# A change to a kernel

A Trainium2 kernel in Tile for eight cores. Each change is traced through the code before it is run; then its result is given, and at the end why.

## The inputs

From the reference program:

~~~python
D_MODEL = 1024
BATCH = 1
SEQ = 512
DEPTH = 2
HEAD_DIM = 64
A_HEADS = 8
A_KV_HEADS = 2
B_GROUPS = ((128, 1), (512, 4), (2048, 16))
B_HEADS_PER_GROUP = 4
B_HEADS = len(B_GROUPS) * B_HEADS_PER_GROUP
GRID_W = 64
ROPE_THETA = 10000.0
Q_BLOCK = 128
N_EXPERTS = 16
N_GROUPS = 4
EXPERTS_PER_GROUP = N_EXPERTS // N_GROUPS
TOP_K = 2
D_EXPERT = 256
LN_EPS = 1e-5
RMS_EPS = 1e-6
DN_ALPHA = (2.0 * DEPTH) ** 0.25
DN_BETA = (8.0 * DEPTH) ** -0.25
A_Q = A_HEADS * HEAD_DIM
A_KV = A_KV_HEADS * HEAD_DIM
B_W = B_HEADS * HEAD_DIM
B_OUT = B_HEADS_PER_GROUP * HEAD_DIM
N_IN = A_Q + 2 * A_KV + 3 * B_W + 2 * D_MODEL
IN_SPLITS = (A_Q, A_Q + A_KV, A_Q + 2 * A_KV, A_Q + 2 * A_KV + B_W,
             A_Q + 2 * A_KV + 2 * B_W, A_Q + 2 * A_KV + 3 * B_W)
kernel_name = "hybrid_gqa_dilated_moe_encoder"
_drawn_inputs = setup_float32
def setup_float32(seed: int = 0) -> dict:
    key = jax.random.key(0)
    ks = jax.random.split(key, 24)
    f32 = jnp.float32
    n = lambda k, shape, sc: jax.random.normal(k, shape, f32) * sc
    d = D_MODEL
    return {
        "x": n(ks[0], (BATCH, SEQ, d), 1.0),
        "c": n(ks[1], (BATCH, d), 1.0),
        "w_ada": n(ks[2], (DEPTH, d, 6 * d), 0.5 * d ** -0.5),
        "b_ada": n(ks[3], (DEPTH, 6 * d), 0.02),
        "w_in": n(ks[4], (DEPTH, d, N_IN), d ** -0.5),
        "q_norm_g": 1.0 + n(ks[5], (DEPTH, HEAD_DIM), 0.02),
        "k_norm_g": 1.0 + n(ks[6], (DEPTH, HEAD_DIM), 0.02),
        "w_branch_a": n(ks[7], (DEPTH, A_Q, d), A_Q ** -0.5),
        "w_branch_b": n(ks[8], (DEPTH, B_OUT, d), B_OUT ** -0.5),
        "w_out": n(ks[9], (DEPTH, d, d), DN_BETA * d ** -0.5),
        "ln1_g": 1.0 + n(ks[10], (DEPTH, d), 0.02),
        "ln1_b": n(ks[11], (DEPTH, d), 0.02),
        "w_router": n(ks[12], (d, N_EXPERTS), d ** -0.5),
        "router_bias": n(ks[13], (N_EXPERTS,), 0.01),
        "w_exp_gate": n(ks[14], (DEPTH, N_EXPERTS, d, D_EXPERT), d ** -0.5),
        "w_exp_up": n(ks[15], (DEPTH, N_EXPERTS, d, D_EXPERT), d ** -0.5),
        "w_exp_down": n(ks[16], (DEPTH, N_EXPERTS, D_EXPERT, d), DN_BETA * D_EXPERT ** -0.5),
        "ln2_g": 1.0 + n(ks[17], (DEPTH, d), 0.02),
        "ln2_b": n(ks[18], (DEPTH, d), 0.02),
    }
def setup_float32(seed=0):
    import zlib
    import numpy as np
    out = dict(_drawn_inputs(seed))
    spreads = {}
    factors = {'b_ada': 4.042, 'q_norm_g': 25.739, 'k_norm_g': 25.245, 'router_bias': 3.338}
    for name, (base, spread) in spreads.items():
        noise = np.random.default_rng([zlib.crc32(name.encode()), seed]).standard_normal(out[name].shape)
        drawn = base * np.exp(spread * noise) if base else spread * noise
        out[name] = __import__('jax').numpy.asarray(drawn.astype(out[name].dtype))
    for name, factor in factors.items():
        out[name] = (out[name] * factor).astype(out[name].dtype)
    return out
def setup_inputs():
    return {k: jnp.asarray(v).astype(jnp.bfloat16) for k, v in setup_float32(0).items()}
~~~

## The kernel

This version passes the check below. Parts that the changes do not touch are left out, as marked.

~~~python
import numpy as np
import ml_dtypes
import concourse.bass as bass
from concourse import mybir
BF = mybir.dt.bfloat16
F32 = mybir.dt.float32
ALU = mybir.AluOpType
ACTF = mybir.ActivationFunctionType
AX = mybir.AxisListType
G = [list(range(8))]
ALPHA = float((2.0 * 2) ** 0.25)
LN_EPS = 1e-5
RMS_EPS = 1e-6
def input_shard_spec():
    return {}
def _consts():
    bf = ml_dtypes.bfloat16
    ident = np.eye(128, dtype=np.float32).astype(bf)
    r = np.arange(4)[None, :]
    m = np.arange(128)[:, None]
    t = 4 * m + r
    row = (t // 64).astype(np.float32)
# ... lines 23 to 27 left out
    sgn = np.tile(np.array([-1.0, 1.0], np.float32), 32)
    sin = sin * sgn
    scale = np.array([1.0, 8.0], np.float32)[None, None, :, None]
    rope = np.stack([cos[:, :, None, :] * scale, sin[:, :, None, :] * scale], 1)
    rope = rope.astype(np.float32)
    BIG = 1e30
# ... lines 34 to 57 left out
def kernel(tc, ins, outs):
# ... lines 59 to 67 left out
    pidv = nc.vector.partition_id()
    V, S, P_, T, SY = nc.vector, nc.scalar, nc.gpsimd, nc.tensor, nc.sync
    import contextlib
    with contextlib.ExitStack() as es:
# ... lines 72 to 75 left out
        def psA(dt=F32, shape=(128, 512)):
            return pp.tile(list(shape), dt, tag="psA", bufs=4, name="psA")
        def psB(dt=F32, shape=(128, 512)):
            return pp.tile(list(shape), dt, tag="psB", bufs=4, name="psB")
        NV = 8 + 96 + 64
        vec0 = cp.tile([104, 128], BF, name="vec0")
        vec1 = cp.tile([64, 128], BF, name="vec1")
        ident = cp.tile([128, 128], BF, name="ident")
# ... lines 84 to 86 left out
        wa0 = ap.tile([128, 8, 256], BF, tag="actt", bufs=1, name="wa0")
        w_ada = ins["w_ada"]
        SY.dma_start(out=wa0[:], in_=w_ada[0][:, bass.ds(pid * 256, 256)].rearrange("(k p) n -> p k n", p=128))
        xo = ap.tile([64, 1024], BF, tag="xo", bufs=1, name="xo")
        SY.dma_start(out=xo[:], in_=ins["x"][0].rearrange("(h i r) d -> h r i d", h=2, r=4)
                     [bass.ds(pid % 2, 1), bass.ds(pid // 2, 1)].rearrange("a b i d -> (a b i) d"))
        for i, nm in enumerate(["ln1_g", "ln1_b", "ln2_g", "ln2_b"]):
            SY.dma_start(out=vec1[16 * i:16 * i + 16, :], in_=ins[nm][:, :].rearrange("l (k p) -> (l k) p", p=128))
        w_in = ins["w_in"]
        W = [dict(), dict()]
        def load_qkv(l):
            d = W[l]
            d["tok"] = wp.tile([128, 8, 384], BF, tag="wtok", bufs=1, name="wtok")
            d["ft"] = wp.tile([128, 8, 384], BF, tag="wft", bufs=1, name="wft")
# ... lines 101 to 112 left out
        def load_gate(l):
            d = W[l]
            d["gt"] = wp.tile([128, 8, 256], BF, tag="wgt", bufs=1, name="wgt")
            src = w_in[l].rearrange("(k p) n -> p k n", p=128)
            for i in range(2):
                SY.dma_start(out=d["gt"][:, :, 128 * i:128 * i + 128], in_=src[:, :, bass.ds(pid * 128 + (3072 + 1024 * i), 128)])
        def load_out(l):
            d = W[l]
            d["pa"] = wp.tile([128, 4, 1024], BF, tag="wpa", bufs=1, name="wpa")
            d["pb"] = wp.tile([128, 4, 1024], BF, tag="wpb", bufs=1, name="wpb")
            d["wo"] = wp.tile([128, 8, 1024], BF, tag="wo", bufs=1, name="wo")
            SY.dma_start(out=d["pa"][:], in_=ins["w_branch_a"][l].rearrange("(p q) n -> p q n", q=4))
            for h in range(2):
                SY.dma_start(out=d["pb"][64 * h:64 * h + 64], in_=ins["w_branch_b"][l].rearrange("(p q) n -> p q n", q=4))
            wsrc = ins["w_out"][l].rearrange("(k p) n -> p k n", p=128)
            for h in range(4):
                SY.dma_start(out=d["wo"][:, 2 * h:2 * h + 2], in_=wsrc[:, 2 * h:2 * h + 2])
        def load_moe(l):
            d = W[l]
            d["wg"] = wp.tile([128, 2, 8, 256], BF, tag="wg", bufs=1, name="wg")
            d["wu"] = wp.tile([128, 2, 8, 256], BF, tag="wu", bufs=1, name="wu")
            d["wd"] = wp.tile([128, 2, 2, 1024], BF, tag="wd", bufs=1, name="wd")
            for e in range(2):
                for nm, key in (("w_exp_gate", "wg"), ("w_exp_up", "wu")):
                    SY.dma_start(out=d[key][:, e], in_=ins[nm][l][bass.ds(pid * 2 + e, 1)].rearrange("a (k p) n -> p (a k) n", p=128))
            for e in range(2):
                SY.dma_start(out=d["wd"][:, e], in_=ins["w_exp_down"][l][bass.ds(pid * 2 + e, 1)].rearrange("a (k p) n -> p (a k) n", p=128))
        load_qkv(0)
        load_gate(0)
        wr = cp.tile([128, 8, 16], BF, name="wr")
        rb = cp.tile([64, 16], BF, name="rb")
        sel = cp.tile([16, 256], BF, name="sel")
        slp = cp.tile([128, 3], F32, name="slp")
        rope = ap.tile([128, 2, 4, 2, 64], F32, tag="ys", bufs=2, name="rope")
        dtab = ap.tile([128, 2, 768], BF, tag="yr", bufs=2, name="dtab")
# ... lines 148 to 153 left out
        gqk = cp.tile([128, 2, 2, 64], BF, name="gqk")
        for l in range(2):
            for i, nm in enumerate(["q_norm_g", "k_norm_g"]):
                SY.dma_start(out=gqk[:, l, i, :], in_=ins[nm][l].unsqueeze(0).to_broadcast([128, 64]))
        wa1 = wp.tile([128, 8, 512], BF, tag="wg", bufs=1, name="wa1")
        SY.dma_start(out=wa1[:], in_=w_ada[0][:, bass.ds(pid * 512 + 2048, 512)].rearrange("(k p) n -> p k n", p=128))
        load_out(0)
        wa2 = wp.tile([128, 8, 768], BF, name="wa2")
        SY.dma_start(out=wa2[:], in_=w_ada[1][:, bass.ds(pid * 768, 768)].rearrange("(k p) n -> p k n", p=128))
        load_moe(0)
        onesm = cp.tile([128, 128], BF, name="onesm")
        V.memset(onesm[:], 1.0 / 1024)
        mhalf = cp.tile([128, 64], F32, name="mhalf")
        P_.memset(mhalf[:], -0.5)
        ct = cp.tile([8, 128], F32, name="ct")
        cth = cp.tile([8, 128], F32, name="cth")
        S.activation(cth[:], vec0[0:8, :], ACTF.Tanh, scale=0.5)
        V.scalar_tensor_tensor(ct[:], cth[:], 1.0, vec0[0:8, :], op0=ALU.add, op1=ALU.mult)
        V.tensor_scalar(vec0[0:8, :], ct[:], 0.5, None, op0=ALU.mult)
        pv0 = psB(BF, (128, 104))
        T.transpose(pv0[:], vec0[:], ident[0:104, 0:104])
        vT0 = cp.tile([128, 104], BF, name="vT0")
        V.tensor_copy(vT0[:], pv0[:])
        pv1 = psB(BF, (128, 64))
        T.transpose(pv1[:], vec1[:], ident[0:64, 0:64])
        lnv = cp.tile([128, 4, 2, 8], F32, name="lnv")
        V.tensor_copy(lnv[:], pv1[:].rearrange("p (a l k) -> p a l k", a=4, l=2))
        mod = cp.tile([128, 2, 48], F32, name="mod")
        def mod_part(wt, ncol, dst, bias, name):
            pm = psB(F32, (128, ncol))
            for c in range(ncol):
                for k in range(8):
                    T.matmul(pm[:, c:c + 1], lhsT=wt[:, k, c * 128:(c + 1) * 128], rhs=vT0[:, k:k + 1], start=(k == 0), stop=(k == 7))
            ms = cp.tile([128, ncol], F32, name="ms" + name)
            V.tensor_copy(ms[:], pm[:])
            mr = cp.tile([128, 8, ncol], F32, name="mr" + name)
            with tc.collective(replica_groups=G, shared_outs=[mr[:]], sems=1) as cc:
                inc = cc.remote_dma_broadcast_einops(mr[:], ms[:], remote_sem=cc.sems[0], repeat="R p f -> S p R f")
                cc.wait_inc(cc.sems[0], inc, acquire=[mr[:]])
            V.tensor_tensor(dst, mr[:].rearrange("p r n -> p (r n)"), bias, op=ALU.add)
        mod_part(wa0, 2, mod[:, 0, 0:16], vT0[:, 8:24], "a")
        sc1p = cp.tile([128, 2, 2, 8], F32, name="sc1p")
        V.tensor_scalar(sc1p[:, 0, 0, :], mod[:, 0, 8:16], 1.0, None, op0=ALU.add)
        xT = ap.tile([128, 8, 64], F32, tag="xT", bufs=2, name="xT")
        px = psA(BF, (128, 8, 64))
        for k in range(8):
            T.transpose(px[:, k, :], xo[:, k * 128:(k + 1) * 128], ident[0:64, 0:64])
        V.tensor_copy(xT[:], px[:])
        def bk(v):
            return v.unsqueeze(2).to_broadcast([128, 8, 64])
        def bt(v):
            return v.unsqueeze(1).to_broadcast([128, 8, 64])
        def layer_norm(t, dst):
            st = ap.tile([128, 8, 2, 64], BF, tag="st", bufs=1, name="st")
            S.activation(st[:, :, 0, :], t[:], ACTF.Copy)
            S.activation(st[:, :, 1, :], t[:], ACTF.Square)
            ps = psB(F32, (128, 128))
            for k in range(8):
                T.matmul(ps[:], lhsT=onesm[:], rhs=st[:, k].rearrange("p a t -> p (a t)"), start=(k == 0), stop=(k == 7))
            sm = ap.tile([128, 4, 64], F32, tag="sm", bufs=2, name="sm")
            V.tensor_copy(sm[:, 0, :], ps[:, 0:64])
            V.tensor_tensor(sm[:, 1, :], sm[:, 0, :], sm[:, 0, :], op=ALU.mult)
            V.tensor_tensor(sm[:, 2, :], ps[:, 64:128], sm[:, 1, :], op=ALU.subtract)
            V.tensor_scalar(sm[:, 2, :], sm[:, 2, :], 0.0, LN_EPS, op0=ALU.max, op1=ALU.add)
            S.activation(sm[:, 2, :], sm[:, 2, :], ACTF.Sqrt)
            V.reciprocal(sm[:, 3, :], sm[:, 2, :])
            V.tensor_tensor(dst[:], t[:], bt(sm[:, 0, :]), op=ALU.subtract)
            V.tensor_tensor(dst[:], dst[:], bt(sm[:, 3, :]), op=ALU.mult)
        def modulate(n, l, which, h):
            tmp = ap.tile([128, 8, 64], F32, tag="tmpa", bufs=1, name="tmpa")
            V.tensor_tensor(tmp[:], n[:], bk(sc1p[:, l, which, :]), op=ALU.mult)
            o = 0 if which == 0 else 24
            V.tensor_tensor(h, tmp[:], bk(mod[:, l, o:o + 8]), op=ALU.add)
        bias = cp.tile([128, 2, 768], F32, name="bias")
        for g, (a, b) in enumerate(((0, 512), (512, 640), (640, 768))):
            P_.tensor_scalar(bias[:, :, a:b], dtab[:, :, a:b], slp[:, g:g + 1], None, op0=ALU.mult)
        ropel = cp.tile([128, 2, 2, 4, 2, 64], F32, name="ropel")
        for l in range(2):
            for i in range(2):
                gv = gqk[:, l, i, :]
                P_.tensor_tensor(ropel[:, l, 0, :, i, :], rope[:, 0, :, i, :], gv.unsqueeze(1).to_broadcast([128, 4, 64]), op=ALU.mult)
                for par in range(2):
                    P_.tensor_tensor(ropel[:, l, 1, :, i, par::2], rope[:, 1, :, i, par::2],
                                     gv[:, 1 - par::2].unsqueeze(1).to_broadcast([128, 4, 32]), op=ALU.mult)
        sendT = ap.tile([128, 512], BF, name="sendT")
        V.memset(sendT[:], 0.0)
        for l in range(2):
            d = W[l]
            n0 = ap.tile([128, 8, 64], F32, tag="n0", bufs=2, name="n0")
            layer_norm(xT, n0)
            hown_t = ap.tile([128, 8, 64], BF, tag="hs", bufs=2, name="hs")
            modulate(n0, l, 0, hown_t[:])
            hT = ap.tile([128, 8, 8, 64], BF, tag="hT", bufs=1, name="hT")
# ... lines 247 to 249 left out
            if l == 0:
                mod_part(wa1, 4, mod[:, 0, 16:48], vT0[:, 24:56], "b")
                V.tensor_scalar(sc1p[:, 0, 1, :], mod[:, 0, 32:40], 1.0, None, op0=ALU.add)
            hTf = hT[:].rearrange("p k r t -> p k (r t)")
            hw = ap.tile([128, 8, 256], BF, tag="hw", bufs=1, name="hw")
            V.tensor_copy(hw[:], hTf[:, :, bass.ds((pidv // 4) * 256, 256)])
            qk_sb = ap.tile([128, 4, 128], BF, tag="qk_sb", bufs=1, name="qk_sb")
            vtok = ap.tile([128, 4, 128], BF, tag="vtok", bufs=1, name="vtok")
            tok, ft = d["tok"], d["ft"]
            for hf in range(2):
                pA = psA(F32, (128, 2, 256))
                for i in range(2):
                    r = 2 * hf + i
                    for k in range(8):
                        T.matmul(pA[:, i, :], lhsT=hTf[:, k, r * 128:(r + 1) * 128], rhs=tok[:, k, 0:256], start=(k == 0), stop=(k == 7))
                S.activation(vtok[:, 2 * hf:2 * hf + 2, :], pA[:, :, 128:256], ACTF.Copy)
                sq = ap.tile([128, 2, 128], F32, tag="sq", bufs=2, name="sq")
                S.activation(sq[:], pA[:, :, 0:128], ACTF.Square)
                ss = ap.tile([128, 4], F32, tag="ss", bufs=2, name="ss")
                V.reduce_sum(ss[:], sq[:].rearrange("p i (q e) -> p (i q) e", e=64), axis=AX.X)
                P_.tensor_scalar(ss[:], ss[:], 64 * RMS_EPS, None, op0=ALU.add)
                rs = ap.tile([128, 4], F32, tag="rs", bufs=2, name="rs")
                P_.tensor_tensor(rs[:], ss[:], mhalf[:, 0:4], op=ALU.pow)
                t1 = ap.tile([128, 2, 128], F32, tag="t1", bufs=2, name="t1")
                t2 = ap.tile([128, 2, 128], F32, tag="t2", bufs=2, name="t2")
                C = ropel[:, l, 0, 2 * hf:2 * hf + 2].rearrange("p i q e -> p i (q e)")
                Sn = ropel[:, l, 1, 2 * hf:2 * hf + 2].rearrange("p i q e -> p i (q e)")
                V.tensor_tensor(t1[:], pA[:, :, 0:128], C, op=ALU.mult)
                for par in range(2):
                    V.tensor_tensor(t2[:, :, par::2], pA[:, :, 1 - par:128:2], Sn[:, :, par::2], op=ALU.mult)
                P_.tensor_tensor(t1[:], t1[:], t2[:], op=ALU.add)
                V.tensor_tensor(qk_sb[:, 2 * hf:2 * hf + 2, :].rearrange("p i (q e) -> p (i q) e", e=64),
                                t1[:].rearrange("p i (q e) -> p (i q) e", e=64),
                                rs[:].unsqueeze(2).to_broadcast([128, 4, 64]), op=ALU.mult)
            pV = psA(F32, (128, 2, 128))
            for i in range(2):
                for k in range(8):
                    T.matmul(pV[:, i, :], lhsT=hw[:, k, i * 128:(i + 1) * 128], rhs=tok[:, k, 256:384], start=(k == 0), stop=(k == 7))
            v12 = ap.tile([128, 2, 128], BF, tag="v12", bufs=1, name="v12")
            S.activation(v12[:], pV[:], ACTF.Copy)
            q01 = ap.tile([128, 256], BF, tag="q01", bufs=1, name="q01")
            q2 = ap.tile([64, 256], BF, tag="q2", bufs=1, name="q2")
            k2 = ap.tile([64, 256], BF, tag="k2", bufs=1, name="k2")
            k0 = ap.tile([64, 512], BF, tag="k0", bufs=1, name="k0")
            k1 = ap.tile([128, 256], BF, tag="k1", bufs=1, name="k1")
            p3 = psA()
            for k in range(8):
                T.matmul(p3[:], lhsT=ft[:, k, 256:384], rhs=hTf[:, k, :], start=(k == 0), stop=(k == 7))
            S.activation(k0[:], p3[0:64, :], ACTF.Copy)
            V.tensor_copy(k1[64:128, :], p3[64:128, bass.ds((pidv // 4) * 256, 256)])
            p1 = psA(F32, (128, 256))
            for k in range(8):
                T.matmul(p1[:], lhsT=ft[:, k, 0:128], rhs=hw[:, k, :], start=(k == 0), stop=(k == 7))
            S.activation(q01[:], p1[:], ACTF.Copy, scale=0.125)
            p2 = psA(F32, (128, 256))
            for k in range(8):
                T.matmul(p2[:], lhsT=ft[:, k, 128:256], rhs=hw[:, k, :], start=(k == 0), stop=(k == 7))
            S.activation(q2[:], p2[0:64, :], ACTF.Copy, scale=0.125)
            V.tensor_copy(k2[:], p2[64:128, :])
            pT = psB(BF, (128, 512))
            for r in range(4):
                T.transpose(pT[:, r * 128:(r + 1) * 128], qk_sb[:, r, :], ident[:])
            qT = ap.tile([64, 512], BF, tag="qT", bufs=1, name="qT")
            kT = ap.tile([64, 512], BF, tag="kT", bufs=1, name="kT")
            V.tensor_copy(qT[:], pT[0:64, :])
            S.activation(kT[:], pT[64:128, :], ACTF.Copy)
            def softmax_tail(Pm, sm, nblk, lhs_of, dst):
                ri = ap.tile([128, 1], F32, tag="ri", bufs=3, name="ri")
                V.reciprocal(ri[:], sm)
                dg = ap.tile([128, 128], BF, tag="dg", bufs=3, name="dg")
                P_.tensor_scalar(dg[:], ident[:], ri[:], None, op0=ALU.mult)
                pt = ap.tile([128, 6, 128], BF, tag="pt", bufs=3, name="pt")
                for b0 in range(0, nblk, 4):
                    n = min(4, nblk - b0)
                    pp_ = psB(F32, (128, 4, 128))
                    for b in range(n):
                        T.matmul(pp_[:, b, :], lhsT=Pm[:, (b0 + b) * 128:(b0 + b + 1) * 128], rhs=dg[:], start=True, stop=True)
                    if b0:
                        S.activation(pt[:, b0:b0 + n, :], pp_[:, 0:n, :], ACTF.Copy)
                    else:
                        V.tensor_copy(pt[:, b0:b0 + n, :], pp_[:, 0:n, :])
                for b in range(nblk):
                    T.matmul(dst, lhsT=lhs_of(b), rhs=pt[:, b, :], start=(b == 0), stop=(b == nblk - 1))
            oA = psA(F32, (64, 512))
            for r in range(4):
                sc = psB()
                T.matmul(sc[:], lhsT=qT[:, r * 128:(r + 1) * 128], rhs=kT[:], start=True, stop=True)
                nm = ap.tile([128, 1], F32, tag="nm", bufs=3, name="nm")
                V.tensor_reduce(nm[:], sc[:], axis=AX.X, op=ALU.max, negate=True)
                Pm = ap.tile([128, 768], BF, tag="Pm", bufs=3, name="Pm")
                sm = ap.tile([128, 1], F32, tag="smx", bufs=3, name="smx")
                S.activation(Pm[:, 0:512], sc[:], ACTF.Exp, bias=nm[:], accum_out=sm[:])
                softmax_tail(Pm, sm[:], 4, lambda b: vtok[:, b, 0:64], oA[:, r * 128:(r + 1) * 128])
            S.activation(sendT[0:64, :], oA[:], ACTF.Copy)
            oB = psA(F32, (128, 256))
            for i in range(2):
                s0 = psB()
                T.matmul(s0[:], lhsT=q01[0:64, i * 128:(i + 1) * 128], rhs=k0[:], start=True, stop=True)
                s1 = psB(F32, (128, 256))
                T.matmul(s1[:, 0:128], lhsT=q01[64:128, i * 128:(i + 1) * 128], rhs=k1[64:128, i * 128:(i + 1) * 128], start=True, stop=True)
                s2 = psB(F32, (128, 128))
                T.matmul(s2[:], lhsT=q2[:, i * 128:(i + 1) * 128], rhs=k2[:, i * 128:(i + 1) * 128], start=True, stop=True)
                Sb = ap.tile([128, 768], F32, tag="Sb", bufs=2, name="Sb")
                mx = ap.tile([128, 4], F32, tag="mx", bufs=2, name="mx")
                for n, (src, a, b) in enumerate(((s0[:], 0, 512), (s1[:, 0:128], 512, 640), (s2[:], 640, 768))):
                    V.tensor_tensor_reduce(Sb[:, a:b], src, bias[:, i, a:b], 1.0, -3.0e38 if n == 0 else mx[:, n - 1:n], ALU.add, ALU.max, mx[:, n:n + 1])
                V.tensor_scalar(mx[:, 3:4], mx[:, 2:3], -1.0, None, op0=ALU.mult)
                Pm = ap.tile([128, 768], BF, tag="Pm", bufs=3, name="Pm")
                sm = ap.tile([128, 1], F32, tag="smx", bufs=3, name="smx")
                S.activation(Pm[:], Sb[:], ACTF.Exp, bias=mx[:, 3:4], accum_out=sm[:])
                def lhs_of(b, i=i):
                    if b < 4:
                        return vtok[:, b, 64:128]
                    return v12[:, i, (b - 4) * 64:(b - 3) * 64]
                softmax_tail(Pm, sm[:], 6, lhs_of, oB[64:128, i * 128:(i + 1) * 128])
            V.tensor_copy(sendT[64:128, bass.ds((pidv // 4) * 256, 256)], oB[64:128, :])
            gs = ap.tile([128, 8, 2, 64], BF, tag="gs", bufs=1, name="gs")
            for i in range(2):
                pg = psA()
                for k in range(8):
                    T.matmul(pg[:], lhsT=d["gt"][:, k, i * 128:(i + 1) * 128], rhs=hTf[:, k, :], start=(k == 0), stop=(k == 7))
                tg = ap.tile([128, 512], F32, tag="tg", bufs=2, name="tg")
                S.activation(tg[:], pg[:], ACTF.Tanh, scale=0.5)
                P_.tensor_scalar(gs[:, :, i, :], tg[:].rearrange("p (s t) -> p s t", t=64), 0.5, 0.5, op0=ALU.mult, op1=ALU.add)
            gr = ap.tile([128, 8, 2, 64], BF, tag="gr", bufs=1, name="gr")
            rA = ap.tile([128, 4, 64], BF, tag="rA", bufs=1, name="rA")
            rB = ap.tile([128, 4, 64], BF, tag="rB", bufs=1, name="rB")
            with tc.collective(replica_groups=G, shared_outs=[gr[:]], sems=1) as cc:
                inc = cc.remote_dma_broadcast_einops(gr[:].rearrange("p r i t -> p r (i t)"), gs[:].rearrange("p r i t -> p r (i t)"),
                                                     remote_sem=cc.sems[0], rearrange="R p S f -> S p R f")
                cc.wait_inc(cc.sems[0], inc, acquire=[gr[:]])
            with tc.collective(replica_groups=G, shared_outs=[rA[:], rB[:]], sems=2) as cc:
                incA = cc.remote_dma_broadcast_einops(rA[:], sendT[0:64, :], remote_sem=cc.sems[0],
                                                      rearrange="R (i q) (S t) -> S (R i) q t", sizes={"q": 4, "t": 64})
                incB = cc.remote_dma_broadcast_einops(rB[:], sendT[64:128, :], remote_sem=cc.sems[1],
                                                      rearrange="R (i q) (S t) -> S (R i) q t", sizes={"q": 4, "t": 64})
                cc.wait_inc(cc.sems[0], incA, acquire=[rA[:]])
                cc.wait_inc(cc.sems[1], incB, acquire=[rB[:]])
            if l == 0:
                load_qkv(1)
                load_gate(1)
                mod_part(wa2, 6, mod[:, 1, :], vT0[:, 56:104], "c")
                V.tensor_scalar(sc1p[:, 1, 0, :], mod[:, 1, 8:16], 1.0, None, op0=ALU.add)
                V.tensor_scalar(sc1p[:, 1, 1, :], mod[:, 1, 32:40], 1.0, None, op0=ALU.add)
            pa = psA(F32, (128, 8, 64))
            pb = psA(F32, (128, 8, 64))
            for dst, w, src in ((pa, d["pa"], rA), (pb, d["pb"], rB)):
                for dt in range(8):
                    for q in range(4):
                        T.matmul(dst[:, dt, :], lhsT=w[:, q, dt * 128:(dt + 1) * 128], rhs=src[:, q, :], start=(q == 0), stop=(q == 3))
            m1 = ap.tile([128, 8, 64], F32, tag="tmpa", bufs=1, name="m1")
            m2 = ap.tile([128, 8, 64], F32, tag="tmpt", bufs=1, name="m2")
            mT = ap.tile([128, 8, 64], BF, tag="mT", bufs=1, name="mT")
            V.tensor_tensor(m1[:], pa[:], gr[:, :, 0, :], op=ALU.mult)
            V.tensor_tensor(m2[:], pb[:], gr[:, :, 1, :], op=ALU.mult)
            V.tensor_tensor(mT[:], m1[:], m2[:], op=ALU.add)
            px = psA(F32, (128, 8, 64))
            for dt in range(8):
                for k in range(8):
                    T.matmul(px[:, dt, :], lhsT=d["wo"][:, k, dt * 128:(dt + 1) * 128], rhs=mT[:, k, :], start=(k == 0), stop=(k == 7))
            def residual_ln(px, x_old, goff, which):
                tmp = ap.tile([128, 8, 64], F32, tag="tmpa", bufs=1, name="tmpa")
                V.tensor_tensor(tmp[:], px[:], bk(mod[:, l, goff:goff + 8]), op=ALU.mult)
                t = ap.tile([128, 8, 64], F32, tag="tmpt", bufs=1, name="tmpt")
                V.scalar_tensor_tensor(t[:].rearrange("p k t -> p (k t)"), x_old[:].rearrange("p k t -> p (k t)"), ALPHA,
                                       tmp[:].rearrange("p k t -> p (k t)"), op0=ALU.mult, op1=ALU.add)
                n = ap.tile([128, 8, 64], F32, tag="n0", bufs=2, name="n0")
                layer_norm(t, n)
                x_new = ap.tile([128, 8, 64], F32, tag="xT", bufs=2, name="xT")
                V.tensor_tensor(n[:], n[:], bk(lnv[:, 2 * which, l, :]), op=ALU.mult)
                V.tensor_tensor(x_new[:], n[:], bk(lnv[:, 2 * which + 1, l, :]), op=ALU.add)
                return x_new
            x1 = residual_ln(px, xT, 16, 0)
            n1 = ap.tile([128, 8, 64], F32, tag="n0", bufs=2, name="n0")
            layer_norm(x1, n1)
            h2 = ap.tile([128, 8, 64], F32, tag="h2", bufs=1, name="h2")
            modulate(n1, l, 1, h2[:])
            hhi = ap.tile([128, 8, 64], BF, tag="hs", bufs=2, name="hs")
            V.tensor_copy(hhi[:], h2[:])
            h2T = ap.tile([128, 8, 8, 64], BF, tag="hT", bufs=1, name="h2T")
# ... lines 430 to 432 left out
            hlo = ap.tile([128, 8, 64], BF, tag="hlo", bufs=1, name="hlo")
            P_.tensor_tensor(hlo[:], h2[:], hhi[:], op=ALU.subtract)
            plg = psB(F32, (64, 16))
            for n, hh in enumerate((hhi, hlo)):
                for k in range(8):
                    T.matmul(plg[:], lhsT=hh[:, k, :], rhs=wr[:, k, :], start=(n == 0 and k == 0), stop=(n == 1 and k == 7))
            rt = ap.tile([64, 12, 16], F32, tag="rt", bufs=1, name="rt")
            sco, selv = rt[:, 0, :], rt[:, 1, :]
            S.activation(rt[:, 2, :], plg[:], ACTF.Exp, scale=-1.0)
            V.tensor_scalar(rt[:, 2, :], rt[:, 2, :], 1.0, None, op0=ALU.add)
            V.reciprocal(sco, rt[:, 2, :])
            V.tensor_tensor(selv, sco, rb[:], op=ALU.add)
            s4 = selv.rearrange("p (g e) -> p g e", e=4)
            mx2 = rt[:, 3, 0:8].rearrange("p (g e) -> p g e", e=2)
            mn2 = rt[:, 3, 8:16].rearrange("p (g e) -> p g e", e=2)
            V.tensor_tensor(mx2, s4[:, :, 0:2], s4[:, :, 2:4], op=ALU.max)
            V.tensor_tensor(mn2, s4[:, :, 0:2], s4[:, :, 2:4], op=ALU.min)
            t1_, t2_, t3_, gr_ = (rt[:, 4, 4 * i:4 * i + 4] for i in range(4))
            V.tensor_tensor(t1_, mx2[:, :, 0], mx2[:, :, 1], op=ALU.max)
            V.tensor_tensor(t2_, mx2[:, :, 0], mx2[:, :, 1], op=ALU.min)
            V.tensor_tensor(t3_, mn2[:, :, 0], mn2[:, :, 1], op=ALU.max)
            V.tensor_tensor(t2_, t2_, t3_, op=ALU.max)
            V.tensor_tensor(gr_, t1_, t2_, op=ALU.add)
            gm = rt[:, 5, 0:1]
            V.reduce_max(gm, gr_, axis=AX.X)
            ig = rt[:, 5, 4:8]
            V.tensor_scalar(ig, gr_, gm, None, op0=ALU.is_ge)
            w4 = rt[:, 6, :].rearrange("p (g e) -> p g e", e=4)
            V.tensor_tensor(w4, s4, t2_.unsqueeze(2).to_broadcast([64, 4, 4]), op=ALU.is_ge)
            V.tensor_tensor(w4, w4, ig.unsqueeze(2).to_broadcast([64, 4, 4]), op=ALU.mult)
            V.tensor_tensor(rt[:, 7, :], rt[:, 6, :], sco, op=ALU.mult)
            dn = rt[:, 5, 8:9]
            V.reduce_sum(dn, rt[:, 7, :], axis=AX.X)
            V.reciprocal(rt[:, 5, 9:10], dn)
            cmb = ap.tile([64, 16], BF, tag="cmb", bufs=1, name="cmb")
            V.tensor_scalar(cmb[:], rt[:, 7, :], rt[:, 5, 9:10], None, op0=ALU.mult)
            pct = psB(BF, (16, 64))
            T.transpose(pct[:], cmb[:], ident[0:64, 0:64])
            cts = ap.tile([16, 64], BF, tag="cts", bufs=1, name="cts")
            V.tensor_copy(cts[:], pct[:])
            ctr = ap.tile([16, 8, 64], BF, tag="ctr", bufs=1, name="ctr")
# ... lines 474 to 477 left out
            cb = ap.tile([128, 2, 512], BF, tag="cb", bufs=1, name="cb")
            act = ap.tile([128, 2, 2, 512], BF, tag="actt", bufs=1, name="actt")
            pre = []
            for e in range(2):
                for f in range(2):
                    pg, pu = psA(), psA()
                    for dst, w in ((pg, d["wg"]), (pu, d["wu"])):
                        for k in range(8):
                            T.matmul(dst[:], lhsT=w[:, e, k, f * 128:(f + 1) * 128], rhs=h2f[:, k, :], start=(k == 0), stop=(k == 7))
                    th = ap.tile([128, 512], F32, tag="tg", bufs=2, name="tg")
                    S.activation(th[:], pg[:], ACTF.Tanh, scale=0.5)
                    sl = ap.tile([128, 512], F32, tag="sl", bufs=2, name="sl")
# ... lines 490 to 497 left out
            for c in range(2):
                ys = ap.tile([128, 8, 4, 64], BF, tag="ys", bufs=2, name="ys")
                yr = ap.tile([128, 8, 4, 64], BF, tag="yr", bufs=2, name="yr")
# ... lines 501 to 520 left out
            class _V:
                def __init__(self, a): self.a = a
                def __getitem__(self, i): return self.a
            xT = residual_ln(_V(pffv), x1, 40, 1)
        xb = ap.tile([128, 8, 64], BF, tag="hs", bufs=2, name="hs")
# ... lines 526 to 529 left out
        og = ap.tile([64, 1024], BF, tag="xo", bufs=1, name="og")
        V.tensor_copy(og[:], po[:].rearrange("p k d -> p (k d)"))
        oall = wp.tile([64, 8, 1024], BF, tag="wo", bufs=1, name="oall")
# ... lines 533 to 539 left out
~~~

## The check

Each version is built for the chip and then run in the instruction-level simulator with its race detector on. The run must end, and the outputs must be finite and agree with the reference within bounds. A version can fail by a data race, a semaphore race, a deadlock, NaN or inf, wrong values, a read of memory that it has not written, or a refusal by the build. The simulator fills memory that was never written with NaN and refuses most reads of bytes that still belong to an earlier tile. Tile gives a tile its slot at its first write; tiles of one tag take their slots in the order in which the code first writes them, while other ready work may be reordered; a deadlock over slots is found when the kernel is built.

## Change 1, to the kernel above

~~~diff
--- before.py
+++ after.py
@@ -253,22 +253,32 @@
             hTf = hT[:].rearrange("p k r t -> p k (r t)")
             hw = ap.tile([128, 8, 256], BF, tag="hw", bufs=1, name="hw")
             V.tensor_copy(hw[:], hTf[:, :, bass.ds((pidv // 4) * 256, 256)])
+            tok, ft = d["tok"], d["ft"]
+            q01 = ap.tile([128, 256], BF, tag="q01", bufs=1, name="q01")
+            q2 = ap.tile([64, 256], BF, tag="q2", bufs=1, name="q2")
+            k2 = ap.tile([64, 256], BF, tag="k2", bufs=1, name="k2")
+            k0 = ap.tile([64, 512], BF, tag="k0", bufs=1, name="k0")
+            k1 = ap.tile([128, 256], BF, tag="k1", bufs=1, name="k1")
             qk_sb = ap.tile([128, 4, 128], BF, tag="qk_sb", bufs=1, name="qk_sb")
             vtok = ap.tile([128, 4, 128], BF, tag="vtok", bufs=1, name="vtok")
-            tok, ft = d["tok"], d["ft"]
-            for hf in range(2):
+            v12 = ap.tile([128, 2, 128], BF, tag="v12", bufs=1, name="v12")
+            gs = ap.tile([128, 8, 2, 64], BF, tag="gs", bufs=1, name="gs")
+            gr = ap.tile([128, 8, 2, 64], BF, tag="gr", bufs=1, name="gr")
+            def tok_mm(hf):
                 pA = psA(F32, (128, 2, 256))
                 for i in range(2):
                     r = 2 * hf + i
                     for k in range(8):
                         T.matmul(pA[:, i, :], lhsT=hTf[:, k, r * 128:(r + 1) * 128], rhs=tok[:, k, 0:256], start=(k == 0), stop=(k == 7))
-                S.activation(vtok[:, 2 * hf:2 * hf + 2, :], pA[:, :, 128:256], ACTF.Copy)
+                return pA
+            def rope_half(hf, pA):
                 sq = ap.tile([128, 2, 128], F32, tag="sq", bufs=2, name="sq")
                 S.activation(sq[:], pA[:, :, 0:128], ACTF.Square)
+                S.activation(vtok[:, 2 * hf:2 * hf + 2, :], pA[:, :, 128:256], ACTF.Copy)
                 ss = ap.tile([128, 4], F32, tag="ss", bufs=2, name="ss")
                 V.reduce_sum(ss[:], sq[:].rearrange("p i (q e) -> p (i q) e", e=64), axis=AX.X)
+                rs = ap.tile([128, 4], F32, tag="rs", bufs=2, name="rs")
                 P_.tensor_scalar(ss[:], ss[:], 64 * RMS_EPS, None, op0=ALU.add)
-                rs = ap.tile([128, 4], F32, tag="rs", bufs=2, name="rs")
                 P_.tensor_tensor(rs[:], ss[:], mhalf[:, 0:4], op=ALU.pow)
                 t1 = ap.tile([128, 2, 128], F32, tag="t1", bufs=2, name="t1")
                 t2 = ap.tile([128, 2, 128], F32, tag="t2", bufs=2, name="t2")
@@ -277,21 +287,67 @@
                 V.tensor_tensor(t1[:], pA[:, :, 0:128], C, op=ALU.mult)
                 for par in range(2):
                     V.tensor_tensor(t2[:, :, par::2], pA[:, :, 1 - par:128:2], Sn[:, :, par::2], op=ALU.mult)
-                P_.tensor_tensor(t1[:], t1[:], t2[:], op=ALU.add)
+                V.tensor_tensor(t1[:], t1[:], t2[:], op=ALU.add)
                 V.tensor_tensor(qk_sb[:, 2 * hf:2 * hf + 2, :].rearrange("p i (q e) -> p (i q) e", e=64),
                                 t1[:].rearrange("p i (q e) -> p (i q) e", e=64),
                                 rs[:].unsqueeze(2).to_broadcast([128, 4, 64]), op=ALU.mult)
-            pV = psA(F32, (128, 2, 128))
-            for i in range(2):
+            def gate(i):
+                pg = psA()
                 for k in range(8):
-                    T.matmul(pV[:, i, :], lhsT=hw[:, k, i * 128:(i + 1) * 128], rhs=tok[:, k, 256:384], start=(k == 0), stop=(k == 7))
-            v12 = ap.tile([128, 2, 128], BF, tag="v12", bufs=1, name="v12")
-            S.activation(v12[:], pV[:], ACTF.Copy)
-            q01 = ap.tile([128, 256], BF, tag="q01", bufs=1, name="q01")
-            q2 = ap.tile([64, 256], BF, tag="q2", bufs=1, name="q2")
-            k2 = ap.tile([64, 256], BF, tag="k2", bufs=1, name="k2")
-            k0 = ap.tile([64, 512], BF, tag="k0", bufs=1, name="k0")
-            k1 = ap.tile([128, 256], BF, tag="k1", bufs=1, name="k1")
+                    T.matmul(pg[:], lhsT=d["gt"][:, k, i * 128:(i + 1) * 128], rhs=hTf[:, k, :], start=(k == 0), stop=(k == 7))
+                tg = ap.tile([128, 512], F32, tag="tg", bufs=2, name="tg")
+                S.activation(tg[:], pg[:], ACTF.Tanh, scale=0.5)
+                P_.tensor_scalar(gs[:, :, i, :], tg[:].rearrange("p (s t) -> p s t", t=64), 0.5, 0.5, op0=ALU.mult, op1=ALU.add)
+            def b_scores(i):
+                s0 = psB()
+                T.matmul(s0[:], lhsT=q01[0:64, i * 128:(i + 1) * 128], rhs=k0[:], start=True, stop=True)
+                s1 = psB(F32, (128, 256))
+                T.matmul(s1[:, 0:128], lhsT=q01[64:128, i * 128:(i + 1) * 128], rhs=k1[64:128, i * 128:(i + 1) * 128], start=True, stop=True)
+                T.matmul(s1[:, 128:256], lhsT=q2[:, i * 128:(i + 1) * 128], rhs=k2[:, i * 128:(i + 1) * 128], start=True, stop=True)
+                return s0, s1
+            def exp_(src, w, nm, n):
+                Pm = ap.tile([128, 768], BF, tag="Pm", bufs=3, name="Pm")
+                sm = ap.tile([128, 2], F32, tag="smx", bufs=4, name="smx")
+                S.activation(Pm[:, 0:n], src, ACTF.Exp, bias=nm, accum_out=sm[:, 0:1])
+                V.reciprocal(sm[:, 1:2], sm[:, 0:1])
+                dg = ap.tile([128, 128], BF, tag="dg", bufs=3, name="dg")
+                V.tensor_scalar(dg[:], ident[:], sm[:, 1:2], None, op0=ALU.mult)
+                return Pm, dg
+            def b_soft(i, s):
+                Sb = ap.tile([128, 768], F32, tag="Sb", bufs=2, name="Sb")
+                mx = ap.tile([128, 4], F32, tag="mx", bufs=2, name="mx")
+                for n, (src, a, b) in enumerate(((s[0][:], 0, 512), (s[1][:], 512, 768))):
+                    V.tensor_tensor_reduce(Sb[:, a:b], src, bias[:, i, a:b], 1.0, -3.0e38 if n == 0 else mx[:, n - 1:n], ALU.add, ALU.max, mx[:, n:n + 1])
+                V.tensor_scalar(mx[:, 3:4], mx[:, 1:2], -1.0, None, op0=ALU.mult)
+                return exp_(Sb[:], 768, mx[:, 3:4], 768)
+            def a_scores(r):
+                sc = psB()
+                T.matmul(sc[:], lhsT=qT[:, r * 128:(r + 1) * 128], rhs=kT[:], start=True, stop=True)
+                return sc
+            def a_soft(sc):
+                nm = ap.tile([128, 1], F32, tag="nm", bufs=4, name="nm")
+                V.tensor_reduce(nm[:], sc[:], axis=AX.X, op=ALU.max, negate=True)
+                return exp_(sc[:], 512, nm[:], 512)
+            def trans(Pd, nblk, act):
+                Pm, dg = Pd
+                pt = ap.tile([128, 6, 128], BF, tag="pt", bufs=3, name="pt")
+                for b0 in range(0, nblk, 4):
+                    n = min(4, nblk - b0)
+                    pp_ = psB(F32, (128, 4, 128))
+                    for b in range(n):
+                        T.matmul(pp_[:, b, :], lhsT=Pm[:, (b0 + b) * 128:(b0 + b + 1) * 128], rhs=dg[:], start=True, stop=True)
+                    if (b0 > 0) != act:
+                        S.activation(pt[:, b0:b0 + n, :], pp_[:, 0:n, :], ACTF.Copy)
+                    else:
+                        V.tensor_copy(pt[:, b0:b0 + n, :], pp_[:, 0:n, :])
+                return pt
+            def pv(pt, nblk, lhs_of, dst):
+                for b in range(nblk):
+                    T.matmul(dst, lhsT=lhs_of(b), rhs=pt[:, b, :], start=(b == 0), stop=(b == nblk - 1))
+            def vb(i):
+                return lambda b: vtok[:, b, 64:128] if b < 4 else v12[:, i, (b - 4) * 64:(b - 3) * 64]
+            msched = tc.manual_schedule(engines={mybir.EngineType.PE})
+            msched.__enter__()
             p3 = psA()
             for k in range(8):
                 T.matmul(p3[:], lhsT=ft[:, k, 256:384], rhs=hTf[:, k, :], start=(k == 0), stop=(k == 7))
@@ -306,78 +362,55 @@
                 T.matmul(p2[:], lhsT=ft[:, k, 128:256], rhs=hw[:, k, :], start=(k == 0), stop=(k == 7))
             S.activation(q2[:], p2[0:64, :], ACTF.Copy, scale=0.125)
             V.tensor_copy(k2[:], p2[64:128, :])
-            pT = psB(BF, (128, 512))
+            pA0 = tok_mm(0)
+            sB0 = b_scores(0)
+            rope_half(0, pA0)
+            PB0 = b_soft(0, sB0)
+            pA1 = tok_mm(1)
+            sB1 = b_scores(1)
+            rope_half(1, pA1)
+            PB1 = b_soft(1, sB1)
+            pV = psA(F32, (128, 2, 128))
+            for i in range(2):
+                for k in range(8):
+                    T.matmul(pV[:, i, :], lhsT=hw[:, k, i * 128:(i + 1) * 128], rhs=tok[:, k, 256:384], start=(k == 0), stop=(k == 7))
+            S.activation(v12[:], pV[:], ACTF.Copy)
+            gate(0)
+            ptB0 = trans(PB0, 6, False)
+            pT = psA(BF, (128, 512))
             for r in range(4):
                 T.transpose(pT[:, r * 128:(r + 1) * 128], qk_sb[:, r, :], ident[:])
             qT = ap.tile([64, 512], BF, tag="qT", bufs=1, name="qT")
             kT = ap.tile([64, 512], BF, tag="kT", bufs=1, name="kT")
+            S.activation(kT[:], pT[64:128, :], ACTF.Copy)
             V.tensor_copy(qT[:], pT[0:64, :])
-            S.activation(kT[:], pT[64:128, :], ACTF.Copy)
-            def softmax_tail(Pm, sm, nblk, lhs_of, dst):
-                ri = ap.tile([128, 1], F32, tag="ri", bufs=3, name="ri")
-                V.reciprocal(ri[:], sm)
-                dg = ap.tile([128, 128], BF, tag="dg", bufs=3, name="dg")
-                P_.tensor_scalar(dg[:], ident[:], ri[:], None, op0=ALU.mult)
-                pt = ap.tile([128, 6, 128], BF, tag="pt", bufs=3, name="pt")
-                for b0 in range(0, nblk, 4):
-                    n = min(4, nblk - b0)
-                    pp_ = psB(F32, (128, 4, 128))
-                    for b in range(n):
-                        T.matmul(pp_[:, b, :], lhsT=Pm[:, (b0 + b) * 128:(b0 + b + 1) * 128], rhs=dg[:], start=True, stop=True)
-                    if b0:
-                        S.activation(pt[:, b0:b0 + n, :], pp_[:, 0:n, :], ACTF.Copy)
-                    else:
-                        V.tensor_copy(pt[:, b0:b0 + n, :], pp_[:, 0:n, :])
-                for b in range(nblk):
-                    T.matmul(dst, lhsT=lhs_of(b), rhs=pt[:, b, :], start=(b == 0), stop=(b == nblk - 1))
-            oA = psA(F32, (64, 512))
-            for r in range(4):
-                sc = psB()
-                T.matmul(sc[:], lhsT=qT[:, r * 128:(r + 1) * 128], rhs=kT[:], start=True, stop=True)
-                nm = ap.tile([128, 1], F32, tag="nm", bufs=3, name="nm")
-                V.tensor_reduce(nm[:], sc[:], axis=AX.X, op=ALU.max, negate=True)
-                Pm = ap.tile([128, 768], BF, tag="Pm", bufs=3, name="Pm")
-                sm = ap.tile([128, 1], F32, tag="smx", bufs=3, name="smx")
-                S.activation(Pm[:, 0:512], sc[:], ACTF.Exp, bias=nm[:], accum_out=sm[:])
-                softmax_tail(Pm, sm[:], 4, lambda b: vtok[:, b, 0:64], oA[:, r * 128:(r + 1) * 128])
-            S.activation(sendT[0:64, :], oA[:], ACTF.Copy)
+            ptB1 = trans(PB1, 6, True)
             oB = psA(F32, (128, 256))
-            for i in range(2):
-                s0 = psB()
-                T.matmul(s0[:], lhsT=q01[0:64, i * 128:(i + 1) * 128], rhs=k0[:], start=True, stop=True)
-                s1 = psB(F32, (128, 256))
-                T.matmul(s1[:, 0:128], lhsT=q01[64:128, i * 128:(i + 1) * 128], rhs=k1[64:128, i * 128:(i + 1) * 128], start=True, stop=True)
-                s2 = psB(F32, (128, 128))
-                T.matmul(s2[:], lhsT=q2[:, i * 128:(i + 1) * 128], rhs=k2[:, i * 128:(i + 1) * 128], start=True, stop=True)
-                Sb = ap.tile([128, 768], F32, tag="Sb", bufs=2, name="Sb")
-                mx = ap.tile([128, 4], F32, tag="mx", bufs=2, name="mx")
-                for n, (src, a, b) in enumerate(((s0[:], 0, 512), (s1[:, 0:128], 512, 640), (s2[:], 640, 768))):
-                    V.tensor_tensor_reduce(Sb[:, a:b], src, bias[:, i, a:b], 1.0, -3.0e38 if n == 0 else mx[:, n - 1:n], ALU.add, ALU.max, mx[:, n:n + 1])
-                V.tensor_scalar(mx[:, 3:4], mx[:, 2:3], -1.0, None, op0=ALU.mult)
-                Pm = ap.tile([128, 768], BF, tag="Pm", bufs=3, name="Pm")
-                sm = ap.tile([128, 1], F32, tag="smx", bufs=3, name="smx")
-                S.activation(Pm[:], Sb[:], ACTF.Exp, bias=mx[:, 3:4], accum_out=sm[:])
-                def lhs_of(b, i=i):
-                    if b < 4:
-                        return vtok[:, b, 64:128]
-                    return v12[:, i, (b - 4) * 64:(b - 3) * 64]
-                softmax_tail(Pm, sm[:], 6, lhs_of, oB[64:128, i * 128:(i + 1) * 128])
+            pv(ptB0, 6, vb(0), oB[64:128, 0:128])
+            sc = [a_scores(0), a_scores(1)]
+            pv(ptB1, 6, vb(1), oB[64:128, 128:256])
+            PA = [a_soft(sc[0])]
+            gate(1)
             V.tensor_copy(sendT[64:128, bass.ds((pidv // 4) * 256, 256)], oB[64:128, :])
-            gs = ap.tile([128, 8, 2, 64], BF, tag="gs", bufs=1, name="gs")
-            for i in range(2):
-                pg = psA()
-                for k in range(8):
-                    T.matmul(pg[:], lhsT=d["gt"][:, k, i * 128:(i + 1) * 128], rhs=hTf[:, k, :], start=(k == 0), stop=(k == 7))
-                tg = ap.tile([128, 512], F32, tag="tg", bufs=2, name="tg")
-                S.activation(tg[:], pg[:], ACTF.Tanh, scale=0.5)
-                P_.tensor_scalar(gs[:, :, i, :], tg[:].rearrange("p (s t) -> p s t", t=64), 0.5, 0.5, op0=ALU.mult, op1=ALU.add)
-            gr = ap.tile([128, 8, 2, 64], BF, tag="gr", bufs=1, name="gr")
-            rA = ap.tile([128, 4, 64], BF, tag="rA", bufs=1, name="rA")
-            rB = ap.tile([128, 4, 64], BF, tag="rB", bufs=1, name="rB")
             with tc.collective(replica_groups=G, shared_outs=[gr[:]], sems=1) as cc:
                 inc = cc.remote_dma_broadcast_einops(gr[:].rearrange("p r i t -> p r (i t)"), gs[:].rearrange("p r i t -> p r (i t)"),
                                                      remote_sem=cc.sems[0], rearrange="R p S f -> S p R f")
                 cc.wait_inc(cc.sems[0], inc, acquire=[gr[:]])
+            oA = psA(F32, (64, 512))
+            pts = []
+            for r in range(4):
+                if r < 3:
+                    PA.append(a_soft(sc[r + 1]))
+                pts.append(trans(PA[r], 4, r % 2 == 0))
+                if r < 2:
+                    sc.append(a_scores(r + 2))
+                if r >= 1:
+                    pv(pts[r - 1], 4, lambda b: vtok[:, b, 0:64], oA[:, (r - 1) * 128:r * 128])
+            pv(pts[3], 4, lambda b: vtok[:, b, 0:64], oA[:, 384:512])
+            S.activation(sendT[0:64, :], oA[:], ACTF.Copy)
+            msched.__exit__(None, None, None)
+            rA = ap.tile([128, 4, 64], BF, tag="rA", bufs=1, name="rA")
+            rB = ap.tile([128, 4, 64], BF, tag="rB", bufs=1, name="rB")
             with tc.collective(replica_groups=G, shared_outs=[rA[:], rB[:]], sems=2) as cc:
                 incA = cc.remote_dma_broadcast_einops(rA[:], sendT[0:64, :], remote_sem=cc.sems[0],
                                                       rearrange="R (i q) (S t) -> S (R i) q t", sizes={"q": 4, "t": 64})
~~~

### Trace

1. Hunks in order.
 - Tile calls for `q01, q2, k2, k0, k1, v12, gs, gr` move up, with tags and bufs unchanged.
 - The `hf` loop becomes `tok_mm`/`rope_half`; the `vtok` copy moves after `sq`, and the `t1+t2` add moves from `P_` to `V`.
 - New helpers appear: `gate`, `b_scores`, `exp_`, `b_soft`, `a_scores`, `a_soft`, `trans`, `pv`, `vb`. `s2` is gone; its product goes to `s1[:, 128:256]`. `smx` becomes [128,2] with 4 bufs, `nm` has 4 bufs, tag `ri` is removed, and `dg` is made on `V`.
 - `manual_schedule` for PE opens before `p3` and closes after the `sendT[0:64]` copy.
 - `pT` moves from psB to psA. The B branch now precedes the A branch, the gates are interleaved, and the `gr` collective moves ahead of `oA`.

2. Moved tiles. A slot is given at the first write, so an earlier `tile()` call takes nothing. Writers come before readers: `k0`, `k1`, `q01`, `q2` and `k2` are filled from `p3`, `p1` and `p2` before `b_scores(0)`. `v12` is filled from `pV` before the first `pv`. Both `rope_half` calls fill all four `vtok` blocks and `qk_sb` before `pT` and `pv`. `gs[:, :, 0, :]` and `gs[:, :, 1, :]` are both traced before the `gr` collective. No unwritten read arises here.

3. `rope_half`. The statistic is 64 sums of squares per head, as before. `V.tensor_tensor(t1[:], t1[:], t2[:])` has two SBUF operands, both F32 from partition 0, which is legal. `pA` has readers on ACT (`sq`, `vtok`) and DVE (`t1`, `t2`). These share a bank on two engines, and the dependency tracker serializes such pairs within a tensor. `tok` and `ft` are bound before their first use.

4. psA slots, 4 buffers. The first-write order is p3, p1, p2, pA0, pA1, pV, gate0, pT, oB, gate1, oA. pA1 takes p3's slot, freed by the `k0` and `k1` copies. pV takes p1's, freed by `q01`. gate0 takes p2's, freed by `q2` and `k2`. pT needs pA0, freed by `rope_half(0)`; oB needs pA1, freed by `rope_half(1)`; gate1 needs pV, freed by `v12`; oA needs gate0, freed by its Tanh. Every release depends only on PE work earlier in the fixed order, so psA has no cycle.

5. psB slots, 4 buffers. s0(0), s1(0), s0(1), s1(1) fill all four. `trans(PB0)` makes two tiles, needing s0(0) and s1(0), both freed by `b_soft(0)`. `trans(PB1)` needs s0(1) and s1(1), freed by `b_soft(1)`. sc0 and sc1 take the slots of PB0's two tiles, and later ones follow: pp(0), sc2, pp(1), sc3, pp(2), pp(3). pp(1) waits for sc0's max and Exp, already traced. sc3 waits for sc1, whose softmax stands at r=0. No cycle here either.

6. SBUF tags. `Pm` order is PB0, PB1, PA0, PA1, PA2, PA3 over 3 slots: PA1 needs `trans(PB0)` done, PA3 needs `trans(PA[0])` done, and both are earlier on PE. `dg` behaves identically. `pt` order is ptB0, ptB1, pts0..3: pts1 at r=1 needs `pv(ptB0)`, and pts3 at r=3 needs pts0, read by `pv(pts[0], ...)` at r=1. `smx` and `nm` grow by a few bytes per partition, so space is not in question.

7. Softmax numbers. Trip n=0 covers Sb 0:512 with `mx[:, 0:1]`. Trip n=1 covers 512:768, seeded by `mx[:, 0:1]`, result in `mx[:, 1:2]`, which is then negated. Columns 512:640 and 640:768 receive `s1[:, 0:128]` and `s1[:, 128:256]`, matching the old order and `bias[:, i, 512:768]`. Each reduce reads one PSUM tensor only. Values therefore agree if `s1` holds both products intact.

8. Can the two writes of `s1` share a bank? They are
 `T.matmul(s1[:, 0:128], lhsT=q01[64:128, ...], rhs=k1[64:128, ...], ...)` and
 `T.matmul(s1[:, 128:256], lhsT=q2[:, ...], rhs=k2[:, ...], ...)`.
 The first has K = 64 with operands at partitions 64..127. The second has K = 64 with `q2` and `k2` as [64, 256] tiles at partitions 0..63. The row position follows the operands' start partition, so they are row tiles 64 and 0 of one tiling mode. Output is partitions 0..127 in both, bytes 0..511 and 512..1023 of one 2 KiB bank: the same bank in all four quadrants, with 128 fp32 columns per matmul.

9. Does `start=True` on both hurt? The second clears the bank's written bits, but each group is one matmul and nothing accumulates afterwards. The data of columns 0:128 stays, so the flags do no harm.

10. Does anything order the pair? The Trainium skill's PSUM page says different row tiles cannot access one PSUM bank at the same time, that this is up to software, and that two such TensorE writes into one bank × quadrant raise the collision error at 4 or more columns. Its TensorE page says matmuls on different row groups run concurrently, starting about 4 ns apart. In-order start and completion on PE therefore does not keep the 128-column streams apart.
 Between the two lines stands no other instruction or wait, and the inputs `q2` and `k2` can already be ready. Tile gives two TensorE instructions queue order only, which excludes exactly this row-tile case; `manual_schedule` fixes PE order and so puts them back to back. Before the change `s2` was its own psB tile, hence another bank, and `s1` received only one write.

11. For i=1 the same pair repeats with column slice 128:256 of the operands, and again in layer 1: four occurrences. Other adjacent cases: `s0` (row tile 0) and `s1`'s first write (row tile 64) sit in different tiles, hence different banks. `sc` tiles are all row tile 0. `pv` into `oB[64:128]` and `trans` use K = 128. Only `s1` mixes row tiles.

12. Collectives. The `gr` collective precedes the `rA`/`rB` one on every core, as before, each with its own sems and waits. `sendT` halves are both traced before their broadcast.

13. Weighing. Slots, values and first writes close. The unclosed item is step 8's pair, present in every layer and on every core regardless of how the other engines are scheduled, and reached first in `b_scores(0)` of layer 0. The forecast is a PSUM bank conflict between two TensorE writes, reported as a data race.

Verdict before the run: it fails with a data race (chance of passing: 6 in 100).

### Result

The version failed with a data race.

~~~text
concourse.bass_interp.WorkerRaceCondition: Worker process crashed during simulation: 1 (exit code 1), 2 (exit code 1), 3 (exit code 1), 4 (exit code 1), 5 (exit code 1), 6 (exit code 1), 7 (exit code 1), 8 (exit code 1)
Worker 1 raised bass_rust.PsumBankConflict: PSUM bank conflict (core 0): PE WRITE(psB_395) and the earlier PE WRITE(psB_395) both use PSUM bank 1, partitions 0-31, and nothing orders them: the earlier instruction is PE instruction #216 and engine PE is only synchronized with PE instructions through #180. PSUM collision: two Tensor Engine matmuls from different row tiles (stationary operands at SBUF partitions 64 and 0, tiling mode 64x128) write the same PSUM bank quadrant (partitions 0-127 and 0-127) without ordering. The PE array runs different row tiles of one tiling mode concurrently; on tr [cut]
Prior Instruction I-396 :  PE Matmult wait:S[DVE_88]>=22 out=[dt.float32@psB_395_set:[[256, 128], [1, 128]]] in=[dt.bfloat16@k1_336_set+16384:[[256, 64], [1, 128]], dt.bfloat16@q01_332_set+16384:[[256, 64], [1, 128]]] start_tensor_calc=True stop_tensor_calc=True tile_size=(64, 128) tile_position=(64, 0) ldweights=False  update:S[PE_88]++1 layer=timed_kernel
Current Instruction I-397 :  PE Matmult wait:S[DVE_88]>=23 out=[dt.float32@psB_395_set+128:[[256, 128], [1, 128]]] in=[dt.bfloat16@k2_334_set:[[256, 64], [1, 128]], dt.bfloat16@q2_333_set:[[256, 64], [1, 128]]] start_tensor_calc=True stop_tensor_calc=True tile_size=(64, 128) tile_position=(0, 0) ldweights=False  update:S[PE_88]++1 layer=timed_kernel
Prior Instruction Traceback:
File "kernel.py", line 366, in kernel
sB0 = b_scores(0)
File "kernel.py", line 305, in b_scores
T.matmul(s1[:, 0:128], lhsT=q01[64:128, i * 128:(i + 1) * 128], rhs=k1[64:128, i * 128:(i + 1) * 128], start=True, stop=True)
~~~

## Trying a fix

Steps 8 and 10 found it: I-396 at `tile_position=(64, 0)` and I-397 at `(0, 0)` both write `psB_395`, bank 1. One row tile for both writes gives queue order force. Placing `q2` and `k2` at partitions 64 to 127 does so and keeps `s1` merged.

~~~diff
--- before.py
+++ after.py
@@ -256,6 +256,6 @@
             tok, ft = d["tok"], d["ft"]
             q01 = ap.tile([128, 256], BF, tag="q01", bufs=1, name="q01")
-            q2 = ap.tile([64, 256], BF, tag="q2", bufs=1, name="q2")
-            k2 = ap.tile([64, 256], BF, tag="k2", bufs=1, name="k2")
+            q2 = ap.tile([128, 256], BF, tag="q2", bufs=1, name="q2")
+            k2 = ap.tile([128, 256], BF, tag="k2", bufs=1, name="k2")
             k0 = ap.tile([64, 512], BF, tag="k0", bufs=1, name="k0")
             k1 = ap.tile([128, 256], BF, tag="k1", bufs=1, name="k1")
@@ -304,5 +304,5 @@
                 s1 = psB(F32, (128, 256))
                 T.matmul(s1[:, 0:128], lhsT=q01[64:128, i * 128:(i + 1) * 128], rhs=k1[64:128, i * 128:(i + 1) * 128], start=True, stop=True)
-                T.matmul(s1[:, 128:256], lhsT=q2[:, i * 128:(i + 1) * 128], rhs=k2[:, i * 128:(i + 1) * 128], start=True, stop=True)
+                T.matmul(s1[:, 128:256], lhsT=q2[64:128, i * 128:(i + 1) * 128], rhs=k2[64:128, i * 128:(i + 1) * 128], start=True, stop=True)
                 return s0, s1
             def exp_(src, w, nm, n):
@@ -361,6 +361,6 @@
             for k in range(8):
                 T.matmul(p2[:], lhsT=ft[:, k, 128:256], rhs=hw[:, k, :], start=(k == 0), stop=(k == 7))
-            S.activation(q2[:], p2[0:64, :], ACTF.Copy, scale=0.125)
-            V.tensor_copy(k2[:], p2[64:128, :])
+            S.activation(q2[64:128, :], p2[0:64, :], ACTF.Copy, scale=0.125)
+            V.tensor_copy(k2[64:128, :], p2[64:128, :])
             pA0 = tok_mm(0)
             sB0 = b_scores(0)
~~~

Both writes of `s1` now come from row tile 64, so PE queue order separates them. Each partition still holds 512 bytes of `q2` and of `k2`, and the unwritten lower halves are never read. The new `q2` copy shifts partitions 0 to 63 up by 64, the mirror of the old `k2` copy. PSUM slots are unchanged. The main risk is a fault in the moved collective or the PE schedule that the early stop hid. Chance of passing: 87 in 100.

The patched version passed the check.

The run confirms that with both writes of `s1` in row tile 64 the conflict is gone, and that no second fault stood behind it; the patched version was not run on a chip. The patch cures the fault: queue order is enough within one row tile. It keeps the merged `s1` and gives up only the overlap of the two products. The three hunks belong together, and no other printed place needs mending.

## Why change 1 failed

The rule is from the Trainium skill's PSUM page: different row tiles may not access one bank at the same time, and software has to keep them apart. The message adds that the PE array runs different row tiles of one tiling mode concurrently, so queue order does not do so. Before the change the product of `q2` and `k2` went to its own tile `s2`, hence another bank.

A chip is at risk too: that page reports such pairs measured on trn2, with error 1004 at 4 or more fp32 columns. This kernel on a chip: not run.

The trace in hindsight. The forecast was right. Steps 8 and 10 decided it. Step 11 is right about the neighbours of row tile 64, and its conclusion, "Only `s1` mixes row tiles", holds for the printed code. Its "four occurrences" recounts as 2 values of i times 2 layers.

Two statements do not hold, and neither touches the forecast. Step 3 speaks of "64 sums of squares per head"; each column of `ss` is one sum of 64 squares. Step 10 says that no wait stands between the two writes; the message shows that I-397 carries its own wait, for DVE count 23, but that count does not order it after I-396.

Step 6 on space is right: per partition and counted without padding, `nm` goes from 3 × 4 to 4 × 4 bytes and `smx` from 3 × 4 to 4 × 8. The failing run had already reached `b_scores(0)`, so the build found no deadlock over slots, as steps 4 to 6 expected. The patched version passed with the same PSUM slots and with the `gr` collective in its new place ahead of `oA`, which bears out steps 7 and 12 for that version.

To carry over. When a change packs matmul outputs from separate PSUM tiles into one, compare the start partitions of their SBUF operands: matmuls of one tiling mode, narrower than 128 rows, that start at different partitions are different row tiles, and writing one bank quadrant from both needs more than queue order.
